# A change to a kernel

A Trainium2 kernel in raw Bass. Each change is traced through the code before it is run; then its result is given, and at the end why.

## The inputs

From the reference program:

~~~python
D_MODEL = 1024
BATCH = 1
SEQ = 1024
DEPTH = 2
DEC_BATCH = 8
DEC_SEQ = 8
PAST_LEN = 256
PAGE_SIZE = 128
MI_HEADS = 4
MI_DQK = 64
MI_DV = 128
MI_CHUNK = 64
GD_HEADS = 4
GD_DK = 128
GD_DV = 128
GD_CONV = 4
GD_CHUNK = 64
NSA_HEADS = 8
NSA_KV_HEADS = 2
HEAD_DIM = 64
CMP_BLOCK = 32
CMP_STRIDE = CMP_BLOCK // 2
CMP_HIDDEN = 256
SEL_BLOCK = 64
SEL_TOPN = 16
WINDOW = 512
FORCE_SCORE = 1e4
FOX_HEADS = 8
Q_BLOCK = 128
N_BUCKETS = 32
MAX_DISTANCE = 128
D_FF = 4 * D_MODEL
EPS = 1e-6
NEG_BIG = -1e30
N_EVEN = (DEPTH + 1) // 2
N_ODD = DEPTH // 2
MI_QKW = MI_HEADS * MI_DQK
MI_VW = MI_HEADS * MI_DV
GD_KW = GD_HEADS * GD_DK
GD_VW = GD_HEADS * GD_DV
GD_CONV_CH = 2 * GD_KW + GD_VW
EVEN_SPLITS = (MI_QKW, MI_QKW, MI_VW, MI_VW, MI_HEADS, MI_HEADS,
               GD_KW, GD_KW, GD_VW, GD_VW, GD_HEADS, GD_HEADS)
EVEN_MIX = MI_VW + GD_VW
NSA_KVW = NSA_KV_HEADS * HEAD_DIM
ODD_MIX = (NSA_HEADS + FOX_HEADS) * HEAD_DIM
kernel_name = 'hybrid_mlstm_gdn_nsa_fox_step'
~~~

The reference program's inputs, by name, type and shape:

~~~text
x_prompt: float32 [1, 1024, 1024]
x_sample: float32 [8, 8, 1024]
state_mlstm_c: float32 [1, 8, 4, 64, 128]
state_mlstm_n: float32 [1, 8, 4, 64]
state_mlstm_m: float32 [1, 8, 4]
state_gdn_s: float32 [1, 8, 4, 128, 128]
state_gdn_conv: float32 [1, 8, 3, 1536]
cache_nsa_kv: float32 [1, 20, 128, 4, 2, 64]
state_nsa_win: float32 [1, 8, 256, 2, 2, 64]
cache_fox_kv: float32 [1, 20, 128, 2, 8, 64]
cache_fox_logf: float32 [1, 20, 128, 8]
page_table: int32 [8, 2]
norm_mix: float32 [2, 1024]
norm_mlp: float32 [2, 1024]
norm_final: float32 [1024]
w_up: float32 [2, 1024, 4096]
w_down: float32 [2, 4096, 1024]
w_in_even: float32 [1, 1024, 3600]
w_out_even: float32 [1, 1024, 1024]
mi_b_i: float32 [1, 4]
mi_b_f: float32 [1, 4]
mi_norm: float32 [1, 512]
gd_conv_w: float32 [1, 4, 1536]
gd_a_log: float32 [1, 4]
gd_dt_bias: float32 [1, 4]
gd_norm: float32 [1, 128]
w_in_odd: float32 [1, 1024, 2848]
w_out_odd: float32 [1, 1024, 1024]
nsa_cmp_pos: float32 [1, 2, 32, 64]
nsa_cmp_w1: float32 [1, 2, 2048, 256]
nsa_cmp_w2: float32 [1, 2, 256, 64]
fox_b_f: float32 [1, 8]
rel_bias: float32 [32, 8]
~~~

## The kernel

This version passes the check below. Parts that the changes do not touch are left out, as marked.

~~~python
from contextlib import ExitStack, contextmanager
import numpy as np
import concourse.bass as bass
from concourse import mybir
F32 = mybir.dt.float32
F32R = mybir.dt.float32r
I32 = mybir.dt.int32
ALU = mybir.AluOpType
ACT = mybir.ActivationFunctionType
AX = mybir.AxisListType.X
P = 128
DM = 1024
# ... lines 13 to 16 left out
TOK = NPROMPT + NS
# ... lines 18 to 31 left out
        self.sem, self.values, self.count, self.first = handle, values, 0, not values
# ... lines 33 to 81 left out
HALVES = ((1, 0), (0, 1), (0, 0))
# ... lines 83 to 88 left out
    raw, half, one = W["raw"], W["half"], W["ones"][:].unsqueeze(1).to_broadcast([P, KT, P])
# ... lines 90 to 94 left out
def stream(pr, name, ps, W, tiles, following=None, arrive=(), leave=(), norm=None, store=None, halves=(), first=False, ahead=None, stores=()):
    nc = pr.nc
    total = len(tiles)
    raw, half, one = W["raw"], W["half"], W["ones"][:].unsqueeze(1).to_broadcast([P, KT, P])
    with pr.stage(name, steps=["pe", "act", "dve"], sems=["w0", "w1", "high", "split", "arrive", "leave", "stored", "raw0", "raw1"] + (FIRST if following else []),
                  inherited=[sem for sem, _ in stores]) as (block, s):
        pe_, act_, dve_ = s["pe"], s["act"], s["dve"]
# ... lines 102 to 105 left out
        def need(e, who, name):
            e.wait_ge(on[who].sem, on[who].at(name))
# ... lines 108 to 149 left out
                    pool.wait_ge(pe_.sem, pe_.at(("product", g - 2)))
                nc.gpsimd.tensor_tensor(r32(half[0][:, g % 2]), raw[:, g % 2], one, ALU.mult).then_inc(s["high"], 1)
# ... lines 152 to 155 left out
                pool.wait_ge(pe_.sem, pe_.at(("product", total - 2)))
# ... lines 157 to 177 left out
                        mm.then_inc(pe_.sem, pe_.mark(("product", n) if c == 2 else ("product", n, c)))
# ... lines 179 to 196 left out
                mm.then_inc(pe_.sem, pe_.mark(("product", n)))
# ... lines 198 to 210 left out
                        e.wait_ge(pe_.sem, pe_.at(("product", n, j // size) if size and j < 2 * size else ("product", n)))
# ... lines 212 to 297 left out
def load_x(pr, I, xT, hn, plain, xin, junk, state, hist, wcol, identr, gcols, rstd, C, ps, following):
# ... lines 299 to 301 left out
    with ExitStack() as c:
        with pr.stage("loadx", steps=["pe", "act", "dve", "pool"], sems=["x0", "x1", "x2", "x3", "pad", "state", "ident", "gains", "ones"] + FIRST) as (block, s):
# ... lines 304 to 359 left out
                    pool.wait_ge(act_.sem, act_.at(("high", i, 0)))
                    nc.gpsimd.tensor_tensor(r32(xT[:, 0:4, wide(i)]), xT[:, 0:4, wide(i)], r32(hn[:, 0:4, wide(i)]), ALU.subtract) \
                        .then_inc(pool_.sem, pool_.mark(("low", i)))
                    pool.wait_ge(pool_.sem, pool_.at(("low", i)))
# ... lines 364 to 368 left out
                def step(name, ins):
                    ins.then_inc(act_.sem, act_.mark(name))
# ... lines 371 to 387 left out
            def _(dve):
                V = nc.vector
                def step(name, ins):
                    ins.then_inc(dve_.sem, dve_.mark(name))
# ... lines 392 to 399 left out
                def lower(i):
                    dve.wait_ge(act_.sem, act_.at(("high", i, 1)))
                    step(("low", i), V.tensor_tensor(r32(xT[:, 4:8, wide(i)]), xT[:, 4:8, wide(i)], r32(hn[:, 4:8, wide(i)]), ALU.subtract))
# ... lines 403 to 421 left out
def mlstm(pr, I, O, C, Z, GC, RT, G, gam, blocks, bufs, ps):
    nc = pr.nc
    room = Arena(*bufs)
    order = [NC] + list(range(NC))
# ... lines 426 to 433 left out
    den, ssq, fac, part = (room([P, NC + 1, 4]) for n in range(4))
# ... lines 435 to 441 left out
    N = [bank(ps, 4 + x)[:, 0:258].rearrange("p (y v) -> p y v", y=2) for x in (0, 1)]
# ... lines 443 to 458 left out
    with pr.stage("mlstm", steps=["pe", "act", "dve", "pool"], sems=["sel", "sel0", "masks", "later", "state", "blocks", "gam", "gate", "st"]) as (block, s):
        pe_, act_, dve_, pool_ = s["pe"], s["act"], s["dve"], s["pool"]
        @block.sync
        def _(sp):
# ... lines 463 to 478 left out
            sp.dma_start(gate, G[0:4].rearrange("h p t -> p h t")).then_inc(s["gate"], 16)
# ... lines 480 to 500 left out
            def need(st, name):
                pe.wait_ge(st.sem, st.at(name))
# ... lines 503 to 607 left out
        def _(act):
            A = nc.scalar
            def need(st, name):
                act.wait_ge(st.sem, st.at(name))
            def step(name, ins):
                ins.then_inc(act_.sem, act_.mark(name))
            def prepare(i):
                k, r = order.index(i), token_rows(i)
                D = of(i, dt, dts)
# ... lines 617 to 640 left out
            def high(k):
# ... lines 642 to 661 left out
        def _(pool):
            E = nc.gpsimd
            def need(st, name):
                pool.wait_ge(st.sem, st.at(name))
            def step(name, ins):
                ins.then_inc(pool_.sem, pool_.mark(name))
                pool.wait_ge(pool_.sem, pool_.at(name))
# ... lines 669 to 687 left out
                step(("low", k), E.tensor_tensor(r32(Z[:, 4:8, w]), Z[:, 4:8, w], r32(Z[:, 0:4, w]), ALU.subtract))
        @block.vector
        def _(dve):
            V = nc.vector
            def step(name, ins):
                ins.then_inc(dve_.sem, dve_.mark(name))
            def need(st, name):
                dve.wait_ge(st.sem, st.at(name))
# ... lines 696 to 711 left out
                step(("D", i), V.tensor_tensor(of(i, dt, dts)[0:r, :, 0:r], RB[0:r, :, 0:r], over_heads(mask[0:r, 0:r]), ALU.add))
# ... lines 713 to 716 left out
            def weights(i):
                r = token_rows(i)
                need(act_, ("dt", i))
                D = of(i, dt, dts)
# ... lines 721 to 824 left out
def deltanet(pr, I, O, C, Z, GC, RT, beta_rows, G, gam, W, following, bufs, ps):
# ... lines 826 to 837 left out
    S, kd = (t[:, 0:1024].rearrange("p (a h t) -> p a h t", a=2, h=4) for t in sample2)
# ... lines 839 to 848 left out
    U = [blocks[:, 2048:3072].rearrange("p (s t) -> p s t", t=32), RT[:, 0:1024].rearrange("p (s t) -> p s t", t=32)]
    V = [half_columns(blocks[:, 1024:1536]), half_columns(inv[0][:, 4:8].rearrange("p i h t -> p (i h t)"))]
# ... lines 851 to 874 left out
    order = [NC] + list(range(NC))
# ... lines 876 to 901 left out
    with pr.stage("delta", steps=["pe", "act", "dve", "pool"], sems=["state", "beta", "low", "lower", "inverse"] + [f"x{i}" for i in range(NC)] + ["out", "last", "gate0", "gate1"] + FIRST) as (block, s):
        pe_, act_, dve_, pool_ = s["pe"], s["act"], s["dve"], s["pool"]
        @block.sync
        def _(sp):
# ... lines 906 to 943 left out
            for k in range(NC + 1):
# ... lines 945 to 950 left out
                if k == NC:
                    sp.wait_ge(dve_.sem, dve_.at(("S", NC - 1)))
                    sp.dma_start(O["p_gdn_s"][0, 0].rearrange("h k v -> k h v"), S[:, NC % 2]).then_inc(s["last"], 16)
                i = order[k]
                sp.dma_start(gate[:, k % 2, :, 0:token_rows(i)], G[4:8, :, cols(i)].rearrange("h p t -> p h t")).then_inc(s[f"gate{k % 2}"], 16)
            sp.wait_ge(s["last"], 16)
        @block.tensor
        def _(pe):
            def need(st, name):
                pe.wait_ge(st.sem, st.at(name))
# ... lines 961 to 1033 left out
            def first(i):
                need(pool_, ("mm", i))
                if i:
                    need(pool_, ("x", i))
                else:
                    need(dve_, ("x", i))
                for h in hs:
                    m = pe.matmul(T1[:, h], mm[:, i % 2, 0, h], x[:, i % 2, h], start=True, stop=True)
                done(m, ("t1", i, 0))
# ... lines 1043 to 1126 left out
        def _(act):
            A = nc.scalar
            def need(st, name):
                act.wait_ge(st.sem, st.at(name))
            def step(name, ins):
                ins.then_inc(act_.sem, act_.mark(name))
            def prepare(i):
                r, k = token_rows(i), order.index(i)
                D, E = dtile(i), etile(i)
# ... lines 1136 to 1205 left out
            def high(k):
# ... lines 1207 to 1229 left out
            def need(st, name):
                pool.wait_ge(st.sem, st.at(name))
            def step(name, ins):
                ins.then_inc(pool_.sem, pool_.mark(name))
                pool.wait_ge(pool_.sem, pool_.at(name))
# ... lines 1235 to 1267 left out
                step(("low", k), G_.tensor_tensor(r32(Z[:, 16:20, w]), Z[:, 16:20, w], r32(Z[:, 8:12, w]), ALU.subtract))
# ... lines 1269 to 1290 left out
        def _(dve):
            V_ = nc.vector
            def step(name, ins):
                ins.then_inc(dve_.sem, dve_.mark(name))
            def need(st, name):
                dve.wait_ge(st.sem, st.at(name))
# ... lines 1297 to 1306 left out
            def prepare(i):
                r, D = token_rows(i), dtile(i)
                mask = C["maskS"] if i == NC else C["maskP"]
                need(pe_, ("GB", i))
                step(("D", i), V_.tensor_tensor(D[:, :, 0:r], GB[0:r, :, 0:r], over_heads(mask[0:r, 0:r]), ALU.add))
# ... lines 1312 to 1317 left out
                M, A = (mts[0:r], ats[0:r]) if i == NC else (mt[:, i], at[:, i])
# ... lines 1319 to 1323 left out
                    step(("last", i), V_.tensor_copy(elast[:, i].rearrange("p (h o) -> p h o", o=1), etile(i)[:, :, P - 1:P]))
# ... lines 1325 to 1334 left out
                    step(("part", g, t), V_.tensor_tensor(part, U[g][:, 0:t, t:t + 1].broadcast_to([P, t, w]), V[g][:, t:t + 1, c:16].broadcast_to([P, t, w]), ALU.mult))
# ... lines 1336 to 1415 left out
                    step(("S", i), V_.tensor_copy(S[:, 1], SU))
# ... lines 1417 to 1441 left out
def layer0_products(pr, I, O, C, hn, low, Z, zg, GC, RT, row, rstd, W, conv_state, gate_tile, G, beta_rows, saved, room, ps):
# ... lines 1443 to 1445 left out
    xs, last, lastT = room([P, 2, NB, 11]), room([P, 12, 27]), room([27, 512])
# ... lines 1447 to 1470 left out
    order = []
# ... lines 1472 to 1475 left out
    raw, half, one = W["raw"], W["half"], W["ones"][:].unsqueeze(1).to_broadcast([P, KT, P])
    with pr.stage("products", steps=["pe", "act", "dve", "pool"],
                  sems=["w0", "w1", "high", "split", "small", "keep", "saved", "beta", "st", "G0", "G1"]) as (block, s):
        pe_, act_, dve_, pool_ = s["pe"], s["act"], s["dve"], s["pool"]
# ... lines 1480 to 1485 left out
        def _(sp):
# ... lines 1487 to 1494 left out
            sp.dma_start(saved, Z[:, 12:20, :].rearrange("p k t -> p (k t)")).then_inc(s["saved"], 16)
# ... lines 1496 to 1504 left out
            for g in range(3, total):
# ... lines 1506 to 1518 left out
                if g >= 25:
                    n = g - 25
                    sp.wait_ge(act_.sem, act_.at(("gate", n)))
                    sp.dma_start(G[n], gt[n % 2]).then_inc(s[f"G{n % 2}"], 16)
            for n in range(4, 8):
                sp.wait_ge(act_.sem, act_.at(("gate", n)))
                sp.dma_start(G[n], gt[n % 2]).then_inc(s[f"G{n % 2}"], 16)
            sp.wait_ge(s["st"], 16 * 8)
            for n in (0, 1):
                sp.wait_ge(s[f"G{n}"], 16 * 4)
        @block.gpsimd
        def _(pool):
            G_ = nc.gpsimd
            def step(name, ins):
                ins.then_inc(pool_.sem, pool_.mark(name))
                pool.wait_ge(pool_.sem, pool_.at(name))
# ... lines 1535 to 1538 left out
            for g in range(1, total):
                pool.wait_ge(s[f"w{g % 2}"], 64 + 16 * (g // 2) if g % 2 else 16 * (g // 2))
                if g >= 2:
                    pool.wait_ge(pe_.sem, pe_.at(("product", g - 2)))
                G_.tensor_tensor(r32(half[0][:, g % 2]), raw[:, g % 2], one, ALU.mult).then_inc(s["high"], 1)
                pool.wait_ge(s["high"], g)
                G_.tensor_tensor(r32(half[1][:, g % 2]), raw[:, g % 2], r32(half[0][:, g % 2]), ALU.subtract).then_inc(s["split"], 1)
        @block.tensor
        def _(pe):
            claimed = []
            def need(st, name):
                pe.wait_ge(st.sem, st.at(name))
# ... lines 1551 to 1557 left out
            def product(g):
                acc = claim(("product", g))
                pe.wait_ge(s["split"], g + 1)
                for k in range(KT):
                    for a, b in HALVES:
                        for c in range(3):
                            mm = pe.matmul(acc[:, c, filled(c)], r32(half[a][:, g % 2, k, :]), r32((hn, low)[b][:, k, chunk(c)]),
                                           start=(k == 0 and (a, b) == HALVES[0]), stop=(k == KT - 1 and (a, b) == HALVES[-1]))
                mm.then_inc(pe_.sem, pe_.mark(("product", g)))
# ... lines 1567 to 1578 left out
            def turn_last(q):
# ... lines 1580 to 1583 left out
                mm.then_inc(pe_.sem, pe_.mark(("last", q)))
            def spread(j):
                acc = claim(("spread", j))
# ... lines 1587 to 1619 left out
        def _(act):
            A = nc.scalar
            def step(name, ins):
                ins.then_inc(act_.sem, act_.mark(name))
            def need(st, name):
                act.wait_ge(st.sem, st.at(name))
# ... lines 1626 to 1628 left out
            def log_terms():
# ... lines 1630 to 1637 left out
                act.wait_ge(s["saved"], 16)
# ... lines 1639 to 1675 left out
        def _(dve):
            V = nc.vector
            def step(name, ins):
                ins.then_inc(dve_.sem, dve_.mark(name))
            def need(st, name):
                dve.wait_ge(st.sem, st.at(name))
# ... lines 1682 to 1685 left out
            def convolve(j):
# ... lines 1687 to 1695 left out
                for d in (1, 2, 3):
                    need(dve_, ("xs1", j) if d == 1 else (f"y{d - 1}s", j))
                    wd = wcol[:, j, 3 - d:4 - d]
# ... lines 1699 to 1701 left out
            def gates_2():
                dve.wait_ge(s["saved"], 16)
# ... lines 1704 to 1712 left out
                step("sp", V.scalar_tensor_tensor(out=R["g"], in0=R["g"], scalar=0.0, in1=R["t2"], op0=ALU.max, op1=ALU.add))
# ... lines 1714 to 1749 left out
            def scale_rows(g):
                what = ("product", g)
                acc, dst = view[what], Z[:, 8 + conv_of[g] if g in conv_of else mlstm_of[g], :]
# ... lines 1753 to 1758 left out
            for g in range(total):
                what = ("product", g)
                need(pe_, what)
                acc = view[what]
# ... lines 1763 to 1771 left out
                elif g in gate_of:
                    n = gate_of[g]
                    if n >= 2:
                        dve.wait_ge(s[f"G{n % 2}"], 16 * (n // 2))
# ... lines 1776 to 1826 left out
def residual_tiles(ws, x, xT, first, total=None, squares=None, high=None, low=None, gcols=None, rounded=True, need={}):
# ... lines 1828 to 1860 left out
def mlp_seven(pr, I, layer, ps, W, wslots, rawd, xT, x, u, row, gx, norm, ending, saved=None):
    nc = pr.nc
    wu, wd = I["w_up"][layer], I["w_down"][layer]
    XH, XL = (t[:].rearrange("p k t -> p (k t)") for t in x)
    UH, UL = (t[:].rearrange("p k t -> p (k t)") for t in u)
    raw, ring = W["raw"], wslots[:].rearrange("p a k m -> p (a k m)")
    hw, qw, hid0 = TOK // 2, TOK // 4, 12 * (TOK // 2)
    G = DFF // (2 * P)
# ... lines 1869 to 1877 stand in the diff
    def place(n, t):
        return 2 * (n % 2) + t
    def quad(k, r, c):
        k0 = TP * (k + 4 * r) + hw * c
        return slice(k0, k0 + hw)
# ... lines 1883 to 1890 stand in the diff
               "1": lambda k: (UH, UL, extra(2, k))}
    block = {11: raw[:, 0, 0:4], 12: raw[:, 0, 4:8], 21: raw[:, 1, 0:4], 22: raw[:, 1, 4:8]}
    sums_of = {"1": (11, 22, ALU.add), "2": (21, 22, ALU.add), "5": (11, 12, ALU.add), "6": (21, 11, ALU.subtract), "7": (12, 22, ALU.subtract)}
    plain_of = {"3": 11, "4": 22}
    def slot(j, half):
        k0 = 1024 * slot_of[j % 4] + 512 * half
        return ring[:, k0:k0 + 512]
    def two(ap):
        return ap.rearrange("p (c n) -> p c n", n=qw)
    def acc(i):
        return ps[:, 1024 * i:1024 * (i + 1)].rearrange("p (c n) -> p c n", n=512)[:, :, 0:qw]
# ... lines 1902 to 1908 stand in the diff
    width = [token_rows(i) for i in range(NC + 1)]
    with pr.stage(f"mlp{layer}", steps=["pe", "act", "dve", "pool"], sems=["second", "up", "down", "stored0", "stored1", "stored2"]) as (block_, s):
        pe_, act_, dve_, pool_ = s["pe"], s["act"], s["dve"], s["pool"]
        @block_.sync
        def _(sp):
            def need(st, name):
                sp.wait_ge(st.sem, st.at(name))
            def load_up(g):
                for j in (0, 1):
                    sp.dma_start(raw[:, j], weight_rows(dict(w=wu[:, 256 * g + P * j:256 * g + P * (j + 1)]))).then_inc(s["up"], 16)
            def load_down(g, part):
                for j in (0, 1):
                    sp.dma_start(rawd[:, j], wd[256 * g + P * j:256 * g + P * (j + 1), 512 * part:512 * (part + 1)]).then_inc(s["down"], 16)
            sp.dma_start(raw[:, 1], weight_rows(dict(w=wu[:, P:2 * P]))).then_inc(s["second"], 16)
            load_down(0, 0)
            need(pool_, "second_low")
# ... lines 1925 to 1938 stand in the diff
                    c = slice(hw, TP) if t else slice(0, hw)
                    sp.dma_start(saved[:, TP * n + c.start:TP * n + c.stop], xT[:, n, c]).then_inc(s[f"stored{y % 3}"], 16)
                for y in (13, 14, 15):
                    sp.wait_ge(s[f"stored{y % 3}"], 16 * (y // 3 + 1))
        @block_.tensor
        def _(pe):
            def need(st, name):
                pe.wait_ge(st.sem, st.at(name))
            def done(m, name):
                m.then_inc(pe_.sem, pe_.mark(name))
            def product(i, w, moved, start, stop):
                for c in range(2):
                    m = pe.matmul(acc(i)[:, c], r32(w), r32(moved[:, qw * c:qw * (c + 1)]), start=start, stop=stop, skip_group_check=True)
                return m
# ... lines 1953 to 1976 left out
            for t in (1, 0):
                if t == 0:
                    need(act_, "row")
                for k in range(KT):
                    for a, b in HALVES:
                        m = product(2 + (1 - t), wb[a][:, k], X[b][:, quad(k % 4, k // 4, t)],
                                    start=(k == 0 and (a, b) == HALVES[0]), stop=(k == KT - 1 and (a, b) == HALVES[-1]))
                done(m, ("plain", 1, t))
            def seven(g, m):
# ... lines 1986 to 1992 stand in the diff
                    need(act_, ("first", g, "2", 1))
                else:
                    need(dve_, ("part", g, "3" if m == "6" else "1"))
                w = [slot(at_job[job], half).rearrange("p (k n) -> p k n", k=4) for half in (0, 1)]
                for k in range(4):
# ... lines 1998 to 2000 left out
                    for a, b in HALVES:
                        mm = product(i, w[a][:, k], (hi, lo)[b][:, cols], start=(m not in "67" and k == 0 and (a, b) == HALVES[0]),
                                     stop=(k == 3 and (a, b) == HALVES[-1]))
                done(mm, job)
# ... lines 2005 to 2048 stand in the diff
        def _(act):
            A = nc.scalar
            def need(st, name):
                act.wait_ge(st.sem, st.at(name))
            def step(name, ins):
                ins.then_inc(act_.sem, act_.mark(name))
            def high_of(job):
                src, view = source(job)
                if job[0] == "M" and job[2] not in plain_of:
                    need(pool_, ("sum", job))
                else:
                    raw_there(act, job)
                    freed(need, job)
                step(("high", job), A.activation(r32(view(0)), src, ACT.Copy))
            def plain_part(n, k):
                src = {0: (k, 0), 1: (k + 4, 1), 2: (k, 0)}[n]
                kk, t = src
                step(("plain", n, k), A.activation(UL[:, extra(n, k)], xT[:, kk, hw * t:hw * t + hw], ACT.Copy, scale=gx[:, kk:kk + 1]))
            def sum_high(m, k):
                need(dve_, ("sum", m, k))
                hi, lo, cols = operand[m](k)
# ... lines 2070 to 2083 stand in the diff
            step("root", A.activation(norm["r"], norm["r"], ACT.Sqrt))
            act.wait_ge(s["second"], 16)
            step("second_high", A.activation(r32(wslots[:, 1]), raw[:, 1], ACT.Copy))
# ... lines 2087 to 2096 left out
            for t in (1, 0):
                unit(0, 0, t)
            for m in "31":
                for k in range(4):
                    sum_high(m, k)
            for t in (1, 0):
                unit(0, 1, t)
# ... lines 2104 to 2114 stand in the diff
                high_of(("M", g, "6"))
# ... lines 2116 to 2129 stand in the diff
        @block_.gpsimd
        def _(pool):
            V = nc.gpsimd
            def need(st, name):
                pool.wait_ge(st.sem, st.at(name))
            def step(name, ins):
                ins.then_inc(pool_.sem, pool_.mark(name))
# ... lines 2137 to 2144 left out
            def low_of(job):
                src, view = source(job)
                need(act_, ("high", job))
                step(("low", job), V.tensor_tensor(r32(view(1)), src, r32(view(0)), ALU.subtract))
# ... lines 2149 to 2179 left out
        def _(dve):
            V = nc.vector
            def need(st, name):
                dve.wait_ge(st.sem, st.at(name))
            def step(name, ins):
                ins.then_inc(dve_.sem, dve_.mark(name))
# ... lines 2186 to 2195 left out
            def sum_in_place(m, k):
                need(pe_, ("plain", 1, 0))
                need(dve_, ("sum", "1", k))
                step(("sum", m, k), V.tensor_tensor(operand[m](k)[1][:, operand[m](k)[2]], UL[:, extra(1 if m == "6" else 0, k)], UL[:, extra(2, k)], ALU.add))
            def sum_low(m, k):
                hi, lo, cols = operand[m](k)
                need(act_, ("sum_high", m, k))
# ... lines 2203 to 2217 stand in the diff
                i = {(1, 0): 1, (1, 1): 3, (0, 0): 0, (0, 1): 2}[(t, n % 2)]
                c = xT[:, n, hw * t:hw * t + hw]
                step(("add", g, n, t), V.tensor_tensor(two(c), two(c), acc(i), ALU.add))
# ... lines 2221 to 2246 left out
            for t in (1, 0):
                need(pe_, ("plain", 1, t))
                hidden_of(0, 1, t, acc(3 - t))
            for t in (1, 0):
                low_of(0, 1, t)
            later = [(sum_in_place, m, k) for m in "76" for k in range(4)] + [(sum_low, m, k) for m in "16" for k in range(4)]
            for n, t in down:
# ... lines 2254 to 2272 stand in the diff
                need(pe_, ("M", g, "6"))
# ... lines 2274 to 2290 stand in the diff
                y = down.index((n, t))
                dve.wait_ge(s[f"stored{y % 3}"], 16 * (y // 3 + 1))
                step(("lower", n, t), V.scalar_tensor_tensor(out=r32(low[:, n, c]), in0=xT[:, n, c], scalar=gcols[:, n:n + 1], in1=r32(high[:, n, c]),
                                                             op0=ALU.mult, op1=ALU.subtract))
            for y, (n, t) in enumerate(down):
                add(G - 1, n, t)
                if low is not None and y >= 2:
# ... lines 2298 to 2307 left out
def layer0(pr, I, O, Cc, xT, hn, wslots, row, rstd, gcols, ps):
    nc = pr.nc
    flat = xT[:].rearrange("p k t -> p (k t)")
    half = [wslots[:, 0:2], wslots[:, 2:4]]
    w = I["w_in_even"][0]
    saved = nc.dram_tensor("x_saved", [P, KT * TP], F32).ap()
    G = nc.dram_tensor("gate_tiles", [8, P, TP], F32).ap()
    beta_rows = nc.dram_tensor("beta_rows", [4, TP], F32).ap()
    with ExitStack() as c:
        Z = two_ways(nc, c, "Z", [P, 20, TP])
# ... lines 2318 to 2332 left out
        last = residual_tiles(lambda n: I["w_out_even"][0][:, P * n:P * (n + 1)],
# ... lines 2334 to 2369 left out
def token_major(pr, I, O, W, xs, panel, total, rstd, stage_buf, gates, ones, ahead, stored, ps):
# ... lines 2371 to 2373 left out
    with pr.stage("tokmajor", steps=["pe", "act", "dve"],
                  sems=["w0", "w1", "first0", "first1", "first2", "first3", "halves", "hist", "rowvalid", "pages", "ahead_raw", "ahead_high", "ahead_low"]) as (block, s):
        pe_, act_, dve_ = s["pe"], s["act"], s["dve"]
# ... lines 2377 to 2404 left out
        def _(sp):
            for q in range(4):
                rows = panel["w"][256 * q:256 * (q + 1), PANELS[0][0]:PANELS[0][0] + 512].rearrange("(k p) m -> p k m", p=P)
                sp.dma_start(panel["raw"][:, q // 2, 2 * (q % 2):2 * (q % 2) + 2, :], rows).then_inc(s[f"first{q}"], 16)
# ... lines 2409 to 2466 left out
        def half(e, st, par, gates_step):
            for u, (n, i) in enumerate(units):
# ... lines 2469 to 2478 left out
                scale = rstd[0:r, i:i + 1]
# ... lines 2480 to 2490 left out
        def _(act):
            for q in range(4):
                act.wait_ge(s[f"first{q}"], 16)
# ... lines 2494 to 2525 left out
def tables(pr, I, O, C, W, T, mix, foxsel, w1, arena, ps):
# ... lines 2527 to 2529 left out
    NU, NSL, UNITS = 12, 4, 384
# ... lines 2531 to 2545 left out
    with pr.stage("tables", steps=["pe", "act", "dve"],
                  sems=["w", "bf", "pages", "gs", "st", "new", "ld", "byd", "windows", "bydT", "windowsT", "rows", "foxsel", "ahead"] + [f"t{k}" for k in range(NSL)]) as (block, s):
        pe_, act_, dve_ = s["pe"], s["act"], s["dve"]
        @block.sync
        def _(sp):
            def need(st, name):
                sp.wait_ge(st.sem, st.at(name))
# ... lines 2553 to 2605 left out
            def need(st, name):
                pe.wait_ge(st.sem, st.at(name))
# ... lines 2608 to 2697 left out
            def need(st, name):
                act.wait_ge(st.sem, st.at(name))
            def step(name, ins):
                ins.then_inc(act_.sem, act_.mark(name))
# ... lines 2702 to 2731 left out
        def _(dve):
            V = nc.vector
            def step(name, ins):
                ins.then_inc(dve_.sem, dve_.mark(name))
            def need(st, name):
                dve.wait_ge(st.sem, st.at(name))
# ... lines 2738 to 2784 left out
            ks = bank(ps, 0)[:, 128:UNITS].rearrange("p (b g n) -> p b g n", b=NB, g=2)
# ... lines 2786 to 2817 left out
def fox_attention(pr, I, O, C, W, T, mix, two, rest, ps):
# ... lines 2819 to 2823 left out
    V, prob, mixq = rest([P, NC, 4, 3 * HD]), rest([P, 3, 512]), rest([P, NC, 2, HD])
    kf = rest([P, 4, NPROMPT])
    part, nm, rec = two([P, 2, NC, 2]), two([P, 2, NC]), two([P, 2, 4])
# ... lines 2827 to 2837 left out
    N = len(steps)
    first = {u: min(n for n in range(N) if steps[n][0] == u) for u in range(len(units))}
    last = {u: max(n for n in range(N) if steps[n][0] == u) for u in range(len(units))}
# ... lines 2841 to 2863 left out
    with pr.stage("fox", steps=["pe", "act", "dve", "pool"], sems=["v0", "v1", "ahead", "copy0", "copy1", "row0", "row1"]) as (block, s):
        pe_, act_, dve_, pool_ = s["pe"], s["act"], s["dve"], s["pool"]
# ... lines 2866 to 2872 left out
        def high_of(h):
            return act_ if h < 2 else pool_
        def low_of(h):
            return pool_ if h < 2 else dve_
# ... lines 2877 to 2884 left out
        def copy_keys(e, h):
            x = h % 2
            e.wait_ge(high_of(h).sem, high_of(h).at(("k_high", h)))
# ... lines 2888 to 2924 left out
            def need(st, name):
                pe.wait_ge(st.sem, st.at(name))
# ... lines 2927 to 3023 left out
        def _(act):
            def need(st, name):
                act.wait_ge(st.sem, st.at(name))
# ... lines 3027 to 3032 left out
            nc.scalar.activation(r32(nF[:, 0, :]), F[0:8, :], ACT.Copy, scale=-1.0).then_inc(act_.sem, act_.mark("nFhigh"))
# ... lines 3034 to 3096 left out
            def step(name, ins):
                ins.then_inc(dve_.sem, dve_.mark(name))
            def need(st, name):
                dve.wait_ge(st.sem, st.at(name))
# ... lines 3101 to 3166 left out
def nsa_attention(pr, I, O, C, W, T, mix, wflat, two, rest, ps):
# ... lines 3168 to 3174 left out
    V = {"sel": rest([P, NC, 3 * HD]), "win": rest([P, NC, 3 * HD]), "cmp": rest([64, 3 * HD])}
    QS, BT, farT = rest([P, 2, NPROMPT]), T["BT"], rest([P, P])
    prob, mixq, part_out = rest([P, 3, 512]), rest([P, 2, 4, HD]), rest([P, 2, 4, HD])
    part, nm, nr = rest([P, 2, 12, 3]), rest([P, 2, 16]), rest([16, 2, P])
# ... lines 3179 to 3186 left out
    U = len(units)
# ... lines 3188 to 3193 left out
    N = len(steps)
    first = {u: min(n for n in range(N) if steps[n][0] == u) for u in range(U)}
    last = {u: max(n for n in range(N) if steps[n][0] == u) for u in range(U)}
# ... lines 3197 to 3227 left out
        pe_, act_, dve_, pool_ = s["pe"], s["act"], s["dve"], s["pool"]
# ... lines 3229 to 3281 left out
            def need(st, name):
                pe.wait_ge(st.sem, st.at(name))
# ... lines 3284 to 3388 left out
            def need(st, name):
                act.wait_ge(st.sem, st.at(name))
# ... lines 3391 to 3481 left out
            def step(name, ins):
                ins.then_inc(dve_.sem, dve_.mark(name))
            def need(st, name):
                dve.wait_ge(st.sem, st.at(name))
# ... lines 3486 to 3607 left out
def sample_attention(pr, I, O, C, W, T, mix, wflat, following, arena, ps):
# ... lines 3609 to 3618 left out
    part, kept = arena([P, 512]), arena([P, NB // 2, P])
    pastn, blocks8, own_pair = arena([P, NB // 2, P]), arena([P, 8]), arena([P, 4])
    with pr.stage("sample", steps=["pe", "act", "dve", "pool"], sems=["in0", "in1", "in2", "in3", "new", "same", "mask"] + FIRST) as (block, s):
        pe_, act_, dve_, pool_ = s["pe"], s["act"], s["dve"], s["pool"]
        KT = [bank(ps, n % 2).rearrange("p (x k) -> p x k", x=2) for n in range(3)]
        S = ps[0:NS, 1024:2560].rearrange("p (k n) -> p k n", k=3)
# ... lines 3625 to 3639 left out
        def _(sp):
# ... lines 3641 to 3643 left out
            sp.dma_start(new[:, 256:512], W["win"][NPROMPT:TOK]).then_inc(s["new"], 16)
# ... lines 3645 to 3657 left out
            def need(st, name):
                pe.wait_ge(st.sem, st.at(name))
# ... lines 3660 to 3749 left out
            def need(st, name):
                act.wait_ge(st.sem, st.at(name))
            def step(name, ins):
                ins.then_inc(act_.sem, act_.mark(name))
# ... lines 3754 to 3789 left out
        def _(pool):
            G = nc.gpsimd
            def need(st, name):
                pool.wait_ge(st.sem, st.at(name))
            def step(name, ins):
                ins.then_inc(pool_.sem, pool_.mark(name))
                pool.wait_ge(pool_.sem, pool_.at(name))
# ... lines 3797 to 3814 left out
            def step(name, ins):
                ins.then_inc(dve_.sem, dve_.mark(name))
            def need(st, name):
                dve.wait_ge(st.sem, st.at(name))
# ... lines 3819 to 3882 left out
def layer1(pr, I, O, C, xT, hn, wslots, row, rstd, ps):
# ... lines 3884 to 3886 left out
    with ExitStack() as c:
        def sb(n, shape, dt=F32):
            return c.enter_context(nc.sbuf_tensor(n, shape, dt))
# ... lines 3890 to 3898 left out
        with ExitStack() as c2:
# ... lines 3900 to 3902 left out
            rows = c2.enter_context(nc.sbuf_tensor("rows", [P, 4, 512], F32))
# ... lines 3904 to 3915 left out
        with ExitStack() as c2:
            w1 = c2.enter_context(nc.sbuf_tensor("cmp_w1", [P, 2, 16, 256], F32))
            with nc.sbuf_tensor("raw2", [P, 2, KT, P], F32) as raw:
# ... lines 3919 to 3935 left out
        pe_, act_, dve_ = s["pe"], s["act"], s["dve"]
# ... lines 3937 to 4021 left out
    scale = np.array([[P] * 4 + [1] * 4, [1 / P] * 8])
# ... lines 4023 to 4053 left out
def program(nc, I, O, values):
    pr = Program(nc, values)
    with ExitStack() as c:
# ... lines 4057 to 4060 left out
        ps = c.enter_context(nc.psum_tensor("ps", [P, 8 * 512], F32))
        row = two_ways(nc, c, "row", [P, TP])
        rstd = c.enter_context(nc.sbuf_tensor("rstd", [P, NC + 1], F32))[:]
        gcols = c.enter_context(nc.sbuf_tensor("gcols", [P, 5, KT], F32))
# ... lines 4065 to 4126 left out
~~~

## The check

Each version is built for the chip and then run in the instruction-level simulator with its race detector on. The run must end, and the outputs must be finite and agree with the reference within bounds. A version can fail by a data race, a semaphore race, a deadlock, NaN or inf, wrong values, a read of memory that it has not written, or a refusal by the build. The simulator fills memory that was never written with NaN and refuses most reads of bytes that still belong to an earlier tile.

## Change 1, to the kernel above

~~~diff
--- before.py
+++ after.py
@@ -1869,9 +1869,12 @@
     total, squares, high, low, gcols, rounded = (ending.get(n) for n in ("total", "squares", "high", "low", "gcols", "rounded"))
     lows = norm["lows"]
     order, slot_of = "2543167", (0, 2, 1, 3)
+    last, last_order = G - 1, "4253167"
     jobs = [("D", 0, t) for t in range(4)]
-    for g in range(1, G):
+    for g in range(1, last - 1):
         jobs += [("M", g, m) for m in order] + [("D", g, t) for t in range(4)]
+    jobs += [("M", last - 1, m) for m in order] + [("M", last, m) for m in last_order]
+    jobs += [("D", g, t) for t in range(4) for g in (last - 1, last)]
     at_job = {job: j for j, job in enumerate(jobs)}
     bank_of = {"2": 0, "5": 1, "4": 2, "3": 3, "1": 0, "6": 3, "7": 0}
     down = [(0, 1), (1, 1), (0, 0), (1, 0)] + [(n, t) for n in range(2, 8) for t in (1, 0)]
@@ -1883,8 +1886,8 @@
     def extra(n, k):
         k0 = hw * (4 * n + k)
         return slice(k0, k0 + hw)
-    def hidden(j, t):
-        k0 = hid0 + TOK * j + hw * t
+    def hidden(g, j, t):
+        k0 = (0 if g == last else hid0) + TOK * j + hw * t
         return slice(k0, k0 + hw)
     operand = {"2": lambda k: (XH, XL, quad(k, 0, 0)), "5": lambda k: (XH, XL, quad(k, 1, 1)), "6": lambda k: (XH, XL, quad(k, 0, 1)),
                "7": lambda k: (XH, XL, quad(k, 1, 0)), "4": lambda k: (UH, UL, extra(0, k)), "3": lambda k: (UH, UL, extra(1, k)),
@@ -1902,7 +1905,8 @@
     def source(job):
         kind, g, m = job
         if kind == "D":
-            return rawd[:, :, 256 * (m % 2):256 * (m % 2 + 1)], lambda half: slot(at_job[job], half).rearrange("p (j n) -> p j n", j=2)
+            x = g - last + 1 if g >= last - 1 else m % 2
+            return rawd[:, :, 256 * x:256 * (x + 1)], lambda half: slot(at_job[job], half).rearrange("p (j n) -> p j n", j=2)
         view = lambda half: slot(at_job[job], half).rearrange("p (k n) -> p k n", k=4)
         return block[plain_of[m]] if m in plain_of else view(1), view
     sums, row8, row_end = bank(ps, 7)[:, 0:NC + 1], ps[:, 3072:4096], bank(ps, 2)[:, CH:CH + TP - NPROMPT]
@@ -1925,14 +1929,24 @@
             load_up(1)
             need(pool_, ("low", ("D", 0, 1)))
             load_down(0, 1)
-            for g in range(1, G):
+            for g in range(1, last - 1):
                 need(pool_, ("low", ("D", g - 1, 3)))
                 load_down(g, 0)
-                if g + 1 < G:
-                    need(pool_, ("low", ("M", g, "7")))
-                    load_up(g + 1)
+                need(pool_, ("low", ("M", g, "7")))
+                load_up(g + 1)
                 need(pool_, ("low", ("D", g, 1)))
                 load_down(g, 1)
+            need(pool_, ("low", ("D", last - 2, 3)))
+            for t in range(4):
+                if t:
+                    need(pool_, ("low", ("D", last, t - 1)))
+                for g in (last - 1, last):
+                    for j in (0, 1):
+                        k0 = 256 * (g - last + 1)
+                        sp.dma_start(rawd[:, j, k0:k0 + 256], wd[256 * g + P * j:256 * g + P * (j + 1), 256 * t:256 * (t + 1)]).then_inc(s["down"], 16)
+                if t == 0:
+                    need(pool_, ("low", ("M", last - 1, "7")))
+                    load_up(last)
             if saved is not None:
                 for y, (n, t) in enumerate(down):
                     need(dve_, ("add", G - 1, n, t))
@@ -1986,7 +2000,12 @@
                 job = ("M", g, m)
                 need(pool_, ("low", job))
                 i = bank_of[m]
-                if m in "2543":
+                if g == last:
+                    for st, name in {"4": [(dve_, ("part", g - 1, "4"))], "2": [(dve_, ("part", g - 1, "7"))], "5": [(act_, ("first", g - 1, "5", 1))],
+                                     "3": [(dve_, ("part", g - 1, "6"))], "1": [(act_, ("first", g, "2", 0)), (dve_, ("part", g, "2"))],
+                                     "6": [(dve_, ("part", g, "3"))], "7": [(dve_, ("part", g, "1"))]}[m]:
+                        need(st, name)
+                elif m in "2543":
                     n, t = {"2": (6, 0), "5": (6, 1), "4": (7, 0), "3": (7, 1)}[m]
                     need(dve_, ("add", g - 1, n, t))
                 elif m == "1":
@@ -2005,44 +2024,50 @@
             def downs(g):
                 held = {(1, 0): 1, (1, 1): 3, (0, 0): 0, (0, 1): 2}
                 for n, t in down:
-                    job = ("D", g, n // 2)
-                    need(pool_, ("low", job))
+                    sides = [last - 1, last] if g == last else [g]
+                    for y in sides:
+                        need(pool_, ("low", ("D", y, n // 2)))
                     i = held[(t, n % 2)]
                     if n >= 2:
                         need(dve_, ("add", g, n - 2, t))
                     elif g == 0:
                         j, tt = {0: (0, 0), 1: (0, 1), 2: (1, 1), 3: (1, 0)}[i]
                         need(dve_, ("hidden", 0, j, tt))
+                    elif g == last:
+                        for st, name in {1: [(act_, ("first", g, "5", 0)), (dve_, ("part", g, "5"))], 3: [(dve_, ("part", g, "6"))],
+                                         0: [(dve_, ("part", g, "7"))], 2: [(act_, ("first", g, "4", 1))]}[i]:
+                            need(st, name)
                     else:
                         st, name = {1: (act_, ("first", g, "5", 1)), 3: (dve_, ("part", g, "6")), 0: (dve_, ("part", g, "7")), 2: (dve_, ("part", g, "4"))}[i]
                         need(st, name)
-                    w = [slot(at_job[job], half).rearrange("p (j n) -> p j n", j=2) for half in (0, 1)]
-                    ks = (0, 1) if t == 1 or g == 0 else (1, 0)
-                    for j in ks:
+                    ks = [(y, j) for y in sides for j in ((0, 1) if t == 1 or y == 0 else (1, 0))]
+                    for y, j in ks:
+                        w = [slot(at_job[("D", y, n // 2)], half).rearrange("p (j n) -> p j n", j=2) for half in (0, 1)]
                         if n < 2:
-                            need(act_, ("high", g, j, t))
+                            need(act_, ("high", y, j, t))
                         for a, b in HALVES:
                             if n < 2 and (a, b) == (0, 1):
-                                need(dve_, ("low", g, j, t))
-                            m = product(i, w[a][:, j, P * (n % 2):P * (n % 2 + 1)], (UH, UL)[b][:, hidden(j, t)],
-                                        start=(j == ks[0] and (a, b) == HALVES[0]), stop=(j == ks[1] and (a, b) == HALVES[-1]))
+                                need(dve_, ("low", y, j, t))
+                            m = product(i, w[a][:, j, P * (n % 2):P * (n % 2 + 1)], (UH, UL)[b][:, hidden(y, j, t)],
+                                        start=((y, j) == ks[0] and (a, b) == HALVES[0]), stop=((y, j) == ks[-1] and (a, b) == HALVES[-1]))
                     done(m, ("down", g, n, t))
             downs(0)
             for g in range(1, G):
-                for m in order:
+                for m in last_order if g == last else order:
                     seven(g, m)
-                downs(g)
+                if g != last - 1:
+                    downs(g)
         def freed(st_wait, job):
             j = at_job[job]
             if j < 4:
                 st_wait(pe_, ("plain", 0) if j < 2 else ("plain", 1, 0))
                 return
             kind, g, m = jobs[j - 4]
-            st_wait(pe_, jobs[j - 4] if kind == "M" else ("down", g, 2 * m + 1, 0))
+            st_wait(pe_, jobs[j - 4] if kind == "M" else ("down", last if g == last - 1 else g, 2 * m + 1, 0))
         def raw_there(e, job):
             kind, g, m = job
             if kind == "D":
-                e.wait_ge(s["down"], 32 * (2 * g + 1 + m // 2))
+                e.wait_ge(s["down"], 64 * (last - 1) + 64 * (m + 1) if g >= last - 1 else 32 * (2 * g + 1 + m // 2))
             else:
                 e.wait_ge(s["up"], 32 * g)
         @block_.scalar
@@ -2070,14 +2095,14 @@
                 step(("sum_high", m, k), A.activation(r32(hi[:, cols]), lo[:, cols], ACT.Copy))
             def unit(g, j, t):
                 need(dve_, ("hidden", g, j, t))
-                h = hidden(j, t)
+                h = hidden(g, j, t)
                 step(("square", g, j, t), A.activation(UL[:, h], UL[:, h], ACT.Square))
                 need(act_, ("square", g, j, t))
                 step(("high", g, j, t), A.activation(r32(UH[:, h]), UL[:, h], ACT.Copy))
             def first(g, m, targets):
                 need(pe_, ("M", g, m))
                 for x, (j, t, sign) in enumerate(targets):
-                    step(("first", g, m, x), A.activation(two(UL[:, hidden(j, t)]), acc(bank_of[m]), ACT.Copy, scale=sign))
+                    step(("first", g, m, x), A.activation(two(UL[:, hidden(g, j, t)]), acc(bank_of[m]), ACT.Copy, scale=sign))
             for k in range(4):
                 plain_part(0, k)
             need(dve_, "mean")
@@ -2104,11 +2129,12 @@
             high_of(("D", 0, 2))
             high_of(("D", 0, 3))
             beside = {"2": [("7", 0), ("7", 1)], "5": [("7", 2), ("7", 3), ("6", 0)], "4": [("6", 1), ("6", 2), ("6", 3)]}
-            for g in range(1, G):
+            for g in range(1, last):
                 for m in "2543":
                     for mm, k in beside.get(m, []) if g == 1 else []:
                         sum_high(mm, k)
                     high_of(("M", g, m))
+                then = [("M", last, m) for m in "4253"] if g == last - 1 else [("D", g, m) for m in range(4)]
                 first(g, "2", ((1, 0, 1.0), (1, 1, -1.0)))
                 high_of(("M", g, "1"))
                 first(g, "5", ((0, 1, 1.0), (0, 0, -1.0)))
@@ -2116,14 +2142,32 @@
                 unit(g, 1, 0)
                 high_of(("M", g, "7"))
                 unit(g, 0, 1)
-                high_of(("D", g, 0))
-                high_of(("D", g, 1))
+                high_of(then[0])
+                high_of(then[1])
                 unit(g, 1, 1)
-                high_of(("D", g, 2))
+                high_of(then[2])
                 unit(g, 0, 0)
-                high_of(("D", g, 3))
+                high_of(then[3])
+            g = last
+            first(g, "4", ((1, 0, 1.0), (0, 0, 1.0)))
+            high_of(("M", g, "1"))
+            first(g, "2", ((1, 1, -1.0),))
+            high_of(("M", g, "6"))
+            unit(g, 1, 0)
+            first(g, "5", ((0, 1, 1.0),))
+            high_of(("M", g, "7"))
+            unit(g, 0, 1)
+            high_of(("D", g - 1, 0))
+            high_of(("D", g, 0))
+            unit(g, 1, 1)
+            high_of(("D", g - 1, 1))
+            unit(g, 0, 0)
+            high_of(("D", g, 1))
             for n, t in down:
                 c = slice(hw * t, hw * t + hw)
+                if (n, t) in ((2, 1), (4, 1)):
+                    high_of(("D", last - 1, 1 + n // 2))
+                    high_of(("D", last, 1 + n // 2))
                 need(dve_, ("add", G - 1, n, t))
                 step(("squared", n, t), A.activation((squares(n) if n else total)[:, c], xT[:, n, c], ACT.Square))
                 step(("scaled", n, t), A.activation(r32(high[:, n, c]) if rounded is not False else high[:, n, c], xT[:, n, c], ACT.Copy, scale=gcols[:, n:n + 1]))
@@ -2203,15 +2247,15 @@
                 need(dve_, ("sum", "6", k))
                 step(("sum_low", m, k), V.tensor_tensor(r32(lo[:, cols]), lo[:, cols], r32(hi[:, cols]), ALU.subtract))
             def hidden_of(g, j, t, src):
-                h = hidden(j, t)
+                h = hidden(g, j, t)
                 rows_ = two(norm["row"][:, hw * t:hw * t + hw])
                 step(("hidden", g, j, t), V.scalar_tensor_tensor(out=two(UL[:, h]), in0=src, scalar=0.0, in1=rows_, op0=ALU.max, op1=ALU.mult))
             def low_of(g, j, t):
-                h = hidden(j, t)
+                h = hidden(g, j, t)
                 need(act_, ("high", g, j, t))
                 step(("low", g, j, t), V.tensor_tensor(r32(UL[:, h]), UL[:, h], r32(UH[:, h]), ALU.subtract))
             def part(g, m, j, t, name):
-                h = hidden(j, t)
+                h = hidden(g, j, t)
                 step(name, V.tensor_tensor(two(UL[:, h]), two(UL[:, h]), acc(bank_of[m]), ALU.add))
             def add(g, n, t):
                 need(pe_, ("down", g, n, t))
@@ -2254,19 +2298,19 @@
                 add(0, n, t)
                 f, m, k = later.pop(0)
                 f(m, k)
-            for g in range(1, G):
+            for g in range(1, last):
                 need(pe_, ("M", g, "4"))
                 need(act_, ("first", g, "2", 1))
                 part(g, "4", 1, 0, ("part0", g, "4"))
                 need(act_, ("first", g, "5", 1))
                 part(g, "4", 0, 0, ("part", g, "4"))
                 need(dve_, ("part0", g, "4"))
-                hidden_of(g, 1, 0, two(UL[:, hidden(1, 0)]))
+                hidden_of(g, 1, 0, two(UL[:, hidden(g, 1, 0)]))
                 need(pe_, ("M", g, "3"))
                 part(g, "3", 0, 1, ("part", g, "3"))
                 low_of(g, 1, 0)
                 need(dve_, ("part", g, "3"))
-                hidden_of(g, 0, 1, two(UL[:, hidden(0, 1)]))
+                hidden_of(g, 0, 1, two(UL[:, hidden(g, 0, 1)]))
                 need(pe_, ("M", g, "1"))
                 part(g, "1", 1, 1, ("part", g, "1"))
                 low_of(g, 0, 1)
@@ -2274,17 +2318,48 @@
                 need(dve_, ("part", g, "1"))
                 part(g, "6", 1, 1, ("part", g, "6"))
                 need(dve_, ("part", g, "6"))
-                hidden_of(g, 1, 1, two(UL[:, hidden(1, 1)]))
+                hidden_of(g, 1, 1, two(UL[:, hidden(g, 1, 1)]))
                 low_of(g, 1, 1)
                 need(pe_, ("M", g, "7"))
                 need(dve_, ("part", g, "4"))
                 part(g, "7", 0, 0, ("part", g, "7"))
                 need(dve_, ("part", g, "7"))
-                hidden_of(g, 0, 0, two(UL[:, hidden(0, 0)]))
+                hidden_of(g, 0, 0, two(UL[:, hidden(g, 0, 0)]))
                 low_of(g, 0, 0)
-                if g + 1 < G:
+                if g < last - 1:
                     for n, t in down:
                         add(g, n, t)
+            g = last
+            need(pe_, ("M", g, "2"))
+            need(act_, ("first", g, "4", 1))
+            part(g, "2", 1, 0, ("part", g, "2"))
+            need(dve_, ("part", g, "2"))
+            hidden_of(g, 1, 0, two(UL[:, hidden(g, 1, 0)]))
+            need(pe_, ("M", g, "5"))
+            h = hidden(g, 0, 0)
+            step(("part", g, "5"), V.tensor_tensor(two(UL[:, h]), two(UL[:, h]), acc(bank_of["5"]), ALU.subtract))
+            low_of(g, 1, 0)
+            need(pe_, ("M", g, "3"))
+            need(act_, ("first", g, "5", 0))
+            part(g, "3", 0, 1, ("part", g, "3"))
+            need(dve_, ("part", g, "3"))
+            hidden_of(g, 0, 1, two(UL[:, hidden(g, 0, 1)]))
+            need(pe_, ("M", g, "1"))
+            need(act_, ("first", g, "2", 0))
+            part(g, "1", 1, 1, ("part", g, "1"))
+            low_of(g, 0, 1)
+            need(pe_, ("M", g, "6"))
+            need(dve_, ("part", g, "1"))
+            part(g, "6", 1, 1, ("part", g, "6"))
+            need(dve_, ("part", g, "6"))
+            hidden_of(g, 1, 1, two(UL[:, hidden(g, 1, 1)]))
+            low_of(g, 1, 1)
+            need(pe_, ("M", g, "7"))
+            need(dve_, ("part", g, "5"))
+            part(g, "7", 0, 0, ("part", g, "7"))
+            need(dve_, ("part", g, "7"))
+            hidden_of(g, 0, 0, two(UL[:, hidden(g, 0, 0)]))
+            low_of(g, 0, 0)
             def lower(n, t):
                 c = slice(hw * t, hw * t + hw)
                 need(act_, ("scaled", n, t))
~~~

### Trace

1. Hunks in order.
 - Job list: `last` = G-1, with G = 4096/256 = 16, so 15. Groups 1 to 13 are unchanged; then M(14), M(15) in "4253167", then the D jobs of 14 and 15 in pairs.
 - `hidden(g, j, t)`: group 15 moves to column 0 of UH/UL.
 - `source`: the D jobs of 14 and 15 use rawd halves 0 and 1.
 - SP: loads go up to group 13, then four quarter loads for both groups, with `load_up(15)` after the first.
 - `seven`: new bank waits for g 15.
 - `downs`: both groups in one accumulation; `downs(14)` is dropped.
 - `freed` and `raw_there`: new names and counts.
 - ACT: a `then` list, a new tail for group 15, and D quarters 2 and 3 inside the ending loop.
 - DVE: group loop to 14, a tail for 15, and adds only below 14.

2. Hidden space. `hid0` = 12*(TOK//2), and `extra(n, k)` for n 0..2 fills exactly [0, 12*hw). Hidden 15 covers columns 0 to 4*hw, which are `extra(0, k)`, the operands of product "4". Does a write hit them before PE reads them? Product "4" is first in `last_order`. The first writer is `first(g, "4", ...)`, which begins `need(pe_, ("M", g, m))`. High parts into UH come later on ACT, after that wait. DVE touches those columns only after `need(act_, ("first", g, "4", 1))`. `sum_in_place` reads `extra(0, k)` only during group 0. Those operands are dead in time, and hidden 14 at `hid0` is not overwritten.

3. Algebra. The normal group gives (1,0)=M2+M4, (0,1)=M5+M3, (1,1)=-M2+M1+(M3+M6), (0,0)=-M5+M4+(M1+M7), because 6 and 7 accumulate in banks 3 and 0. Tail: first 4 puts +M4 into (1,0) and (0,0); first 2 puts -M2 into (1,1); part 2 completes (1,0); first 5 puts +M5 into (0,1); part 5 is `ALU.subtract` from (0,0); parts 3, 1, 6 and 7 follow. All four sums agree, and the signs are right.

4. Accumulator waits for M(15), taking acc pairs.
 - "4" on 2: last reader is part(14,"4"), waited; its earlier part0 is before it on the DVE counter.
 - "2" on 0: part(14,"7").
 - "5" on 1: first(14,"5",1).
 - "3" on 3: part(14,"6").
 - "1" on 0 again: readers of M2 are first(15,"2",0) and part(15,"2"), both waited.
 - "6" continues on M3 after part 3; "7" continues on M1 after part 1.
 Start is false only for 6 and 7, and no other product starts in those banks between. Each bank has its reader named.

5. `downs(15)` banks: (0,1) on 1 waits first(15,"5",0) and part(15,"5"), the two readers of M5. (1,1) on 3 waits part 6; (0,0) on 0 waits part 7; (1,0) on 2 waits first(15,"4",1), and M4 has no DVE reader in this group. Later n wait `("add", g, n - 2, t)`, which DVE marks through `add(G - 1, n, t)`. For t=1 `ks` = (14,0),(14,1),(15,0),(15,1): one start, one stop at `ks[-1]`. The adds of 14 are folded in, so leaving out its separate adds loses nothing.

6. Slots. Group 0 takes 0-3, groups 1-13 take 143 more to 146, M14 is 147-153, M15 is 154-160, D pairs are 161-168. D(14,0)=161 follows 157 = M(15,"3"); D(15,0) follows M(15,"1"); 163 follows "6"; 164 follows "7"; 165 and 166 follow D(14,0) and D(15,0), giving ("down",15,1,0); 167 and 168 give ("down",15,3,0). Does `freed` name a mark that is never made? ("down",14,...) is replaced by `last if g == last - 1`. M(15,"4")=154 follows M(14,"3"), also marked.

7. ACT order: M14 2,5,4,3,1,6,7, then `then` 4,2,5,3 of 15, then 1,6,7, D(14,0), D(15,0), D(14,1), D(15,1), and in the ending D(.,2) before (2,1) and D(.,3) before (4,1). That is the job order.

8. Down counts. Groups 0-13 give 28 parts of 32, so 896 = 64*14 = `64 * (last - 1)`. Each quarter adds four DMAs, 64, and the wait is 896+64(m+1). Could a later quarter fill an earlier count? Quarter t is issued after low(D(15,t-1)), whose high waited for the full earlier count. This satisfies the Trainium skill's DMA page, where only the full increment tells that the data has landed. Quarter 0 follows low(D(13,3)), whose own wait is 32*28 = 896. Contents: columns 256t, rows by group, halves 0 and 1, as `source` reads.

9. Cycles. SP: quarter 0, then low(M(14,"7")), `load_up(15)`, then low(D(15,0)). M(15) highs wait up 32*15; low(M(14,"7")) does not need that load in the printed lines. ACT at first(15,"4") waits on PE M4, which waits on pool low of `then[0]`, issued earlier, and part(14,"4"). unit(15,1,0) needs M2 and part 2 only; it precedes first 5, and DVE's low(1,0) precedes need of M3, so no circle. unit(15,0,0) needs M7, whose high is issued before. In the ending, high D(.,2) at y=4 needs down(1,0), y=3, which waits only on work already issued. High D(.,3) at y=8 needs down(3,0), y=7, which needs add y=3; the DVE lowers before it need scaled up to y=5, already made. PE needs D(.,3) from y=12. The chain ends.

10. DVE reads: part 5 reads (0,0) after first(4,1); part 7 waits part 5; part 6 waits part 1; each `hidden_of` waits its part. The same-engine dependencies have semaphores, as the Trainium skill's VectorE page requires. ACT `unit` waits hidden and square. All operands are SBUF and one PSUM input, legal for DVE.

11. The pool walk over jobs is in lines left out and not changed. If it does not follow `jobs`, or makes sums two jobs ahead, M(15,"2") could wait on a load that follows low(M(14,"7")). The printed lines do not show this.

12. Ending buffers. `squares(n)`, `total` and `high` are written after add(15,n,t), while PE still reads columns 0 to 4*hw of UH/UL for later n. Formerly only the last four units were live. Whether any of these buffers lies in U's first columns is bound in left-out callers. `lower` waits on the saves of xT, which suggests low is xT; the others are not determinable here.

13. Weighing: every printed dependency, count, sign and slot closes. The riskiest new access is hidden 15 over `extra(0, k)`, closed at its start by `need(pe_, ("M", g, m))`. What remains is the unseen ending buffers and pool look-ahead. The forecast is a pass, with a data race as the leading alternative.

Verdict before the run: it passes the check (chance of passing: 77 in 100).

### Result

The version failed with a data race.

~~~text
PsumBankConflict: PSUM bank conflict (core 0): DVE READ(ps) and the earlier Activation READ(ps) both use PSUM bank 0, partitions 0-31, and nothing orders them: the earlier instruction is Activation instruction #822 and engine DVE is only synchronized with Activation instructions through #820.
Prior Instruction I-15456 : ACT Activation wait:S[mlp0_pe]>=329 out=[dt.float32@u01_set+1632:[[8736, 128], [1, 544]]] in=[dt.float32@ps_set:[[4096, 128], [512, 2], [1, 272]], 0, -1, 0] func=ActivationFunctionType.Copy  update:S[mlp0_act]++1
Current Instruction I-17183 : DVE TensorTensor wait:S[mlp0_act]>=372 out=[dt.float32@u01_set+1088:[[8736, 128], [1, 544]]] in=[dt.float32@u01_set+1088:[[8736, 128], [1, 544]], dt.float32@ps_set:[[4096, 128], [512, 2], [1, 272]]] op=AluOpType.add  update:S[mlp0_dve]++1
~~~

## Trying a fix

The message reports two reads of PSUM bank 0, by ACT and DVE, that nothing orders. With `hw` = 544, the ACT output at offset 1632 is `hidden(15, 1, 1)`, so this is `first(g, "2", ((1, 1, -1.0),))`. The DVE output at 1088 is `hidden(15, 1, 0)`, written by `part(g, "2", 1, 0, ...)`. DVE waits for `mlp0_act` 372, the mark of `("first", g, "4", 1)` at Activation instruction #820. The high of M "1" is #821 and the conflicting read #822. Both readers follow product "2" alone. The Trainium skill's PSUM page counts colliding reads as errors too. The new tail repeats the slip for "5": the `ALU.subtract` and `first(g, "5", ...)` both read `acc(1)`. A repair must order each pair. ACT issues both reads without needing their DVE partners, so two waits on DVE suffice.

~~~diff
--- before.py
+++ after.py
@@ -2333,8 +2333,10 @@
             need(pe_, ("M", g, "2"))
             need(act_, ("first", g, "4", 1))
+            need(act_, ("first", g, "2", 0))
             part(g, "2", 1, 0, ("part", g, "2"))
             need(dve_, ("part", g, "2"))
             hidden_of(g, 1, 0, two(UL[:, hidden(g, 1, 0)]))
             need(pe_, ("M", g, "5"))
+            need(act_, ("first", g, "5", 0))
             h = hidden(g, 0, 0)
             step(("part", g, "5"), V.tensor_tensor(two(UL[:, h]), two(UL[:, h]), acc(bank_of["5"]), ALU.subtract))
~~~

Each DVE read of M2 and M5 now follows the ACT read of the same banks; M3, M1, M6 and M7 are read by DVE alone and M4 by ACT alone. No circle arises: `first` 2 precedes `unit(g, 1, 0)`, and `first` 5 needs only the hidden part that DVE makes before subtracting. The main risk is a second fault hidden so far, in the ending buffers that may share the first columns of U, or in the unprinted pool walk. A pass is more likely. Chance of passing: 74 in 100.

The patched version deadlocked.

~~~text
DeadlockException: Deadlock detected!
simulate(): machine quiescent with 48 timeline(s) still parked — deadlock:
  core 0 I-14423: parked on DeviceAcquire { device: Engine { engine: PE, component: WAIT_STAGE }, role: OTHER, parts: DeviceParts { mask: 65535, mode: 0 } }
  core 0 I-14423: parked on SemWait { wait: SyncWait { sync_type: semaphore, id: 102, ant_name: Some("mlp0_dve"), wait_mode: sem_ge_imm, wait_value: Some(488), wait_reg: None }, receive_overhead_ns: 29 }
  core 0 I-14424: parked on DeviceAcquire { device: Engine { engine: PE, component: WAIT_STAGE }, role: OTHER, parts: DeviceParts { mask: 65535, mode: 0 } }
  core 0 I-14425: parked on DeviceAcquire { device: Engine { engine: PE, component: WAIT_STAGE }, role: OTHER, parts: DeviceParts { mask: 65535, mode: 0 } }
[cut]
~~~

### A second try, on top of the first

The run shows the bank conflict gone and a deadlock that it likely hid. In the cut text PE instruction I-14423 waits for `mlp0_dve` 488, likely `("add", G - 1, 1, 0)`, for `("down", 15, 3, 0)`; earlier DVE counts are partly unprinted. The printed code closes a circle. SP waits for `low` of D(15, 2) before quarter 3, ahead of its store loop. That low follows an ACT high issued at (2, 1), after `squared` of (1, 0), which needs `add` of (1, 0). DVE makes that add only after `lower(0, 1)`, which waits for `stored0` to reach 16, and SP has not started that store. Trace step 9 left these stores out. The change's quarter loop set it off. The repair must start early stores before quarter 3, yet keep that load ahead of ACT's high at (4, 1); placing it after store y = 3 does both.

~~~diff
--- before.py
+++ after.py
@@ -1938,5 +1938,5 @@
                 load_down(g, 1)
             need(pool_, ("low", ("D", last - 2, 3)))
-            for t in range(4):
+            def quarter(t):
                 if t:
                     need(pool_, ("low", ("D", last, t - 1)))
@@ -1948,4 +1948,6 @@
                     need(pool_, ("low", ("M", last - 1, "7")))
                     load_up(last)
+            for t in range(3 if saved is not None else 4):
+                quarter(t)
             if saved is not None:
                 for y, (n, t) in enumerate(down):
@@ -1953,4 +1955,6 @@
                     c = slice(hw, TP) if t else slice(0, hw)
                     sp.dma_start(saved[:, TP * n + c.start:TP * n + c.stop], xT[:, n, c]).then_inc(s[f"stored{y % 3}"], 16)
+                    if y == 3:
+                        quarter(3)
                 for y in (13, 14, 15):
                     sp.wait_ge(s[f"stored{y % 3}"], 16 * (y // 3 + 1))
~~~

Stores 0 to 3 need adds up to y = 3, and add 3 needs only the store of y = 0, so SP reaches quarter 3. Its wait then needs ACT at y = 4, which depends on add 3 and down y = 3. The load ends before y = 8 needs it. The counts of `down` and `stored` stay the same, as does the path without `saved`. Remaining risks are aliasing of the ending buffers with the first columns of U and the unprinted DVE lines; a pass is somewhat likelier. Chance of passing: 72 in 100.

The patched version passed the check.

The pass, in the simulator and not on a chip, bears out both repairs together. The message names only the reads of M2; that M5 has the same fault is read from the code, and no run tested the wait for M5 alone. The patch cures the faults. It gives up overlap of ACT's and DVE's reads of M2 and M5, and quarter 3 now queues behind four saves.

"`first` 5 needs only the hidden part" is false: it also needs M5. "The load ends before y = 8" is not shown by the code: `raw_there` makes ACT wait for the load there, so it may still be in flight. That `lower(0, 1)` precedes the add was a guess at left-out lines.

## Why change 1 failed

Two engines may not access one PSUM bank and quadrant at once, reads included: this comes from the message and the Trainium skill's PSUM page. A wait of each reader on the producer does not order the readers. Groups 1 to 14 were safe because ACT alone reads M2 and M5 there. A chip could raise an error or read wrong data wherever the two reads overlap: that page measured overlapping ScalarE and VectorE reads as raising `PSUM_COLLISION` in 20 of 20 executes, and says that colliding readers mostly get wrong data.

The second fault rests on queue order. SP issues nothing that stands behind an unmet wait, so a load may not be placed ahead of a store that the load's own wait depends on. Before the change no load waited on work of the ending: the last load followed `("low", ("D", g, 1))`, and the saves came after it.

The trace in hindsight. Step 4 listed the two readers of M2 and checked only that PE waits for them before it overwrites the bank. It assumed that two reads need no order between themselves. Step 5 did the same for "the two readers of M5". Step 13's "every printed dependency, count, sign and slot closes" was therefore false.

Step 9's "The chain ends" was also false. It followed the `scaled` waits through the ending and left out the `stored` ones, and so never asked what SP must finish before it can save. The second run deadlocked. The patched version passes with `quarter(3)` issued after the store of y = 3, which fits that reading, though the call of `lower` is not printed. The ending buffers and the pool walk, which steps 11 to 13 named as what remained, brought no fault in the last run.

To carry over. When a change gives one PSUM bank and quadrant to two engines, two readers included, look for an order between their accesses as well as before the next matmul. When loads are put ahead of stores on one queue, follow the waits on those stores back to the loads.
